# A change to a kernel

A Trainium2 kernel in Tile. Each change is traced through the code before it is run; then its result is given, and at the end why.

## The inputs

From the reference program:

~~~python
D_MODEL = 1024
BATCH = 1
SEQ = 512
DEPTH = 1
N_META = 16
BLOCK = 128
PAD_FRONT = BLOCK - N_META
N_HEADS = 8
QK_NOPE = 64
QK_ROPE = 32
V_DIM = 64
Q_LORA = 256
KV_LORA = 128
ROPE_THETA = 10000.0
ATTN_SCALE = (QK_NOPE + QK_ROPE) ** -0.5
ATTN_WIDTH = N_HEADS * V_DIM
CONV_DIM = 512
CONV_GROUPS = 8
CONV_W = 3
MIX_WIDTH = ATTN_WIDTH + CONV_DIM
IN_COLS = Q_LORA + KV_LORA + QK_ROPE + 3 * CONV_DIM
SPLITS = [Q_LORA, Q_LORA + KV_LORA, Q_LORA + KV_LORA + QK_ROPE,
          Q_LORA + KV_LORA + QK_ROPE + CONV_DIM, Q_LORA + KV_LORA + QK_ROPE + 2 * CONV_DIM]
N_GROUPS = 4
EXPERTS_PER_GROUP = 8
N_EXPERTS = N_GROUPS * EXPERTS_PER_GROUP
TOP_K = 2
D_FF = 256
EPS = 1e-6
NEG_INF = -1e30
kernel_name = "hymba_mla_shortconv_hier_moe"
_drawn_inputs = setup_inputs
def setup_inputs(seed: int = 0) -> dict:
    key = jax.random.key(seed)
    ks = jax.random.split(key, 32)
    f32 = jnp.float32
    def nrm(k, shape, fan_in):
        return jax.random.normal(k, shape, f32) * (fan_in ** -0.5)
    def gain(k, shape):
        return 1.0 + 0.05 * jax.random.normal(k, shape, f32)
    L = DEPTH
    return {
        "x": jax.random.normal(ks[0], (BATCH, SEQ, D_MODEL), f32),
        "positions": jnp.broadcast_to(jnp.arange(SEQ, dtype=jnp.int32), (BATCH, SEQ)),
        "meta_tokens": jax.random.normal(ks[1], (N_META, D_MODEL), f32),
        "pre_mix_norm": gain(ks[2], (L, D_MODEL)),
        "w_in": nrm(ks[3], (L, D_MODEL, IN_COLS), D_MODEL),
        "q_norm": gain(ks[4], (L, Q_LORA)),
        "w_uq": nrm(ks[5], (L, Q_LORA, N_HEADS * (QK_NOPE + QK_ROPE)), Q_LORA),
        "kv_norm": gain(ks[6], (L, KV_LORA)),
        "w_ukv": nrm(ks[7], (L, KV_LORA, N_HEADS * (QK_NOPE + V_DIM)), KV_LORA),
        "conv_w": nrm(ks[8], (L, CONV_W, CONV_DIM), CONV_W),
        "attn_out_norm": gain(ks[9], (L, ATTN_WIDTH)),
        "conv_out_norm": gain(ks[10], (L, CONV_DIM)),
        "w_out": nrm(ks[11], (L, MIX_WIDTH, D_MODEL), MIX_WIDTH),
        "post_mix_norm": gain(ks[12], (L, D_MODEL)),
        "pre_ffn_norm": gain(ks[13], (L, D_MODEL)),
        "w_group_router": nrm(ks[14], (L, D_MODEL, N_GROUPS), D_MODEL),
        "b_group_router": 0.01 * jax.random.normal(ks[15], (L, N_GROUPS), f32),
        "w_expert_router": nrm(ks[16], (L, D_MODEL, N_EXPERTS), D_MODEL),
        "b_expert_router": 0.01 * jax.random.normal(ks[17], (L, N_EXPERTS), f32),
        "w_gate": nrm(ks[18], (L, N_EXPERTS, D_MODEL, D_FF), D_MODEL),
        "w_up": nrm(ks[19], (L, N_EXPERTS, D_MODEL, D_FF), D_MODEL),
        "w_down": nrm(ks[20], (L, N_EXPERTS, D_FF, D_MODEL), D_FF),
        "w_sh_gate": nrm(ks[21], (L, D_MODEL, D_FF), D_MODEL),
        "w_sh_up": nrm(ks[22], (L, D_MODEL, D_FF), D_MODEL),
        "w_sh_down": nrm(ks[23], (L, D_FF, D_MODEL), D_FF),
        "post_ffn_norm": gain(ks[24], (L, D_MODEL)),
    }
def setup_inputs(seed=0):
    import zlib
    import numpy as np
    out = dict(_drawn_inputs(seed))
    spreads = {}
    factors = {'b_group_router': 82.935, 'b_expert_router': 3.627}
    for name, (base, spread) in spreads.items():
        noise = np.random.default_rng([zlib.crc32(name.encode()), seed]).standard_normal(out[name].shape)
        drawn = base * np.exp(spread * noise) if base else spread * noise
        out[name] = __import__('jax').numpy.asarray(drawn.astype(out[name].dtype))
    for name, factor in factors.items():
        out[name] = (out[name] * factor).astype(out[name].dtype)
    return out
~~~

## The kernel

This version passes the check below. Parts that the changes do not touch are left out, as marked.

~~~python
from contextlib import ExitStack
import concourse.bass as bass
import concourse.tile as tile
from concourse import mybir
from concourse.bass import ds
from concourse._compat import with_exitstack
F32 = mybir.dt.float32
F32R = mybir.dt.float32r
BF = mybir.dt.bfloat16
I32 = mybir.dt.int32
AF = mybir.ActivationFunctionType
OP = mybir.AluOpType
AX = mybir.AxisListType
ENG = mybir.EngineType
IOA = bass.IndirectOffsetOnAxis
P = 128
D = 1024
NT = 4
H = 8
SEQ = 512
NMETA = 16
EPS = 1e-6
SCALE = float((64 + 32) ** -0.5)
NE = 32
NP = NE // 2
CAP = 64
BIG = 2048
NEG = -1.0e30
NSLOT = 25
SW = 2056
HLPAIRS = ((0, 0), (0, 1), (1, 0))
INF = float("inf")
NBANK = 8
WARM = 20
AHEAD = 3
OUT_M = 7
K_WO = 1
CONV_FIRST = 10
GLAT = 9.0
W_IDLE = 2.0
LOOK = 3
LAST_EARLY = ()
S_AT = 2
INJ = (1, 2, 3)
F_ALT = (1, 2)
S_GO = 2
P_ROUTER = 0
P_ROUTE = 1
G_POOL = 6
LAT = 0.13
LAT_FROM_PE = 0.28
LAT_TO_PE = 0.2
GROUPS = ((0, 2), (2, 4))
POOL_M = 4
PE_PAIRS = 3
class Progress:
    def __init__(self):
        self.t = dict.fromkeys(("PE", "DVE", "ACT", "POOL", "SP", "DMA"), 0.0)
        self.seen = {}
# ... lines 60 to 73 left out
    def when(self, ap, write=False, eng="PE"):
        name, lo, hi, p0, p1 = self.span(ap)
        t = 0.0
        for a, b, q0, q1, end, w, e in self.seen.get(name, ()):
            if (w or write) and a < hi and lo < b and q0 < p1 and p0 < q1:
                if e != eng:
                    end += LAT_FROM_PE if e == "PE" else LAT_TO_PE if eng == "PE" else LAT
                elif e != "PE" and not write:
                    end += LAT
                t = max(t, end)
        return t
    def mark(self, ap, end, write, eng=None):
        name, lo, hi, p0, p1 = self.span(ap)
        old = self.seen.get(name, [])
        if write:
            old = [r for r in old if not (lo <= r[0] and r[1] <= hi and p0 <= r[2] and r[3] <= p1)]
        self.seen[name] = old[-60:] + [(lo, hi, p0, p1, end, write, eng)]
    def last(self, tile):
        return max([r[4] for r in self.seen.get(tile.name, ())], default=0.0)
    def cost(self, eng, op, outs, ins):
        n = max(q.free_size() for q in outs + ins)
        psum = any(q.space == bass.MemoryType.PSUM for q in outs + ins)
        if eng == "ACT":
            return 0.06 + n / 1200
        if eng == "POOL":
            return 0.13 + n * (0.0008 if op in ("memset", "iota") else 0.0023 if n > 16 else 0.18)
        if op == "reciprocal":
            return 0.06 + n * 0.006
        fast = op in ("tensor_copy", "tensor_scalar", "memset") and not psum
        return 0.065 + n / (1920 if fast else 960)
    def note(self, eng, op, a, k, cost=None):
        def ap(q):
            return hasattr(q, "tensor") and hasattr(q, "ap")
# ... lines 107 to 119 left out
        by = "DMA" if "dma" in op else eng
# ... lines 121 to 134 left out
    def __init__(self, real, name, progress):
        self.real, self.name, self.progress = real, name, progress
    def __getattr__(self, op):
        f = getattr(self.real, op)
        def call(*a, **k):
            r = f(*a, **k)
            self.progress.note(self.name, op, a, k)
            return r
        return call
@with_exitstack
def hymba_kernel(ctx: ExitStack, tc: tile.TileContext, xT, xmT, x, meta, cpk, pos, wqkv, wconv, wuq, wukv,
                 wout, we, g_mix, g_ffn, g_post, wr, br, out):
    nc = tc.nc
    cp = ctx.enter_context(tc.tile_pool(name="cp", bufs=1))
    wk = ctx.enter_context(tc.tile_pool(name="wk", bufs=2))
    sl = ctx.enter_context(tc.tile_pool(name="sl", bufs=NSLOT))
    pp = ctx.enter_context(tc.tile_pool(name="pp", bufs=NBANK, space=bass.MemoryType.PSUM))
    dr = ctx.enter_context(tc.tile_pool(name="dr", bufs=1, space=bass.MemoryType.DRAM))
    ctx.enter_context(tc.manual_schedule())
    PR = Progress()
    V, S, G, Y = (Engine(e, n, PR) for e, n in ((nc.vector, "DVE"), (nc.scalar, "ACT"), (nc.gpsimd, "POOL"),
                                                (nc.sync, "SP")))
    T = nc.tensor
# ... lines 158 to 163 left out
    def slot(name, dt=F32):
        assert Slots.avail, (name, list(Slots.have))
        t = sl.tile([P, SW], dt, name=name, tag="w")
        PR.mark(t, Slots.avail.pop(0), True)
        return t
    def pump():
        while Slots.want and len(Slots.avail) >= len(Slots.want[0][0]):
            names, dt, box = Slots.want.pop(0)
            box.extend(slot(n, dt) for n in names)
        while not Slots.want and Slots.queue and len(Slots.avail) > (Slots.keep if Slots.queue[0][3] is None else 1):
            if Slots.queue[0][3] and not Slots.queue[0][3]():
                break
            name, src, n, _ = Slots.queue.pop(0)
            t = slot(f"ld {name}")
            Y.dma_start(t[:, :n] if len(src.shape) == 2 else t[:, :n].rearrange("p (q d) -> p q d", q=2), src)
            Slots.have[name] = t
    def rel(*tiles):
        Slots.avail += [PR.last(t) for t in tiles]
        pump()
    def keep(n):
        Slots.keep = n
        pump()
    def take(names, *tiles):
        Slots.avail += [PR.last(t) for t in tiles]
        r = [slot(n) for n in names]
        pump()
        return r
    def reserve(*names, dt=F32):
        box = []
        Slots.want.append((names, dt, box))
        pump()
        return box
    def got(name):
        if name not in Slots.have:
            raise RuntimeError(f"{name} is not loaded: free {len(Slots.avail)}, keep {Slots.keep}")
        return Slots.have.pop(name)
    banks = []
    held = []
    def done(t):
        if t in held:
            return INF
        r = PR.seen.get(t.name, ())
        w = max([q[4] for q in r if q[5]], default=0.0)
        e = max([q[4] for q in r if not q[5]], default=-1.0)
        return e if e >= w else INF
    def bank(name):
        t = pp.tile([P, 512], F32, name=name, tag="ps")
        if len(banks) >= NBANK:
            old = min(banks, key=done)
            assert done(old) < INF, (name, [b.name for b in banks])
            PR.mark(t, done(old), True)
            banks.remove(old)
        banks.append(t)
        return t
    def small(shape, name, dt=F32, bufs=1):
        return wk.tile(shape, dt, name=name, bufs=bufs)
    work = []
    def spawn(gen, prio):
        work.append([prio, len(work), None, gen])
        work.sort(key=lambda w: w[0])
    def run(until=None):
        while work and not (until and until()):
# ... lines 226 to 240 left out
            except StopIteration:
                work.remove(best)
    def at(*aps):
        return lambda: max(PR.when(a) for a in aps)
    def free_bank(n=1):
        def f():
            if len(banks) + n <= NBANK:
                return 0.0
            return sorted(done(b) for b in banks)[len(banks) + n - NBANK - 1]
        return f
    def room(n):
        return lambda: 0.0 if len(Slots.avail) >= n else INF
    def loaded(*names):
        return lambda: 0.0 if all(n in Slots.have for n in names) else INF
    def flag(d, *names):
        return lambda: 0.0 if all(n in d for n in names) else INF
    def idle(*eng, early=0.5):
        return lambda: max(PR.t[e] for e in eng) - early
    def every(*needs):
        return lambda: max(f() for f in needs)
    def pe(f, cost, o, *ins, **kw):
        f(o, *ins, **kw)
        PR.note("PE", "mm", (o,) + ins, {}, cost)
    def mm(o, l, r, **kw):
        n = r.free_size()
        cost = max(4 * n / 2400, 0.19) if r.dtype == F32 else max(n / 2400, 0.107 if r.dtype == F32R else 0.055)
        pe(T.matmul, cost, o, l, r, **kw)
    def mm3(o, l, r, start=True, stop=True):
        for n, (a, b) in enumerate(HLPAIRS):
            mm(o, l[a], r[b], start=(start and n == 0), stop=(stop and n == 2))
    def cols(o, l, r, n, **kw):
        pe(T.matmul, max(4 * r.free_size() / 2400, 0.19) / n, o, l, r, **kw)
    def tr(o, i, idn=None):
        pe(T.transpose, 0.107, o, i, ident if idn is None else idn)
    def copy(o, i):
        n = o.free_size()
        if max(PR.t["ACT"], PR.t["PE"]) + 0.06 + n / 1200 <= max(PR.t["DVE"], PR.t["PE"]) + 0.065 + n / 960:
            S.activation(o, i, AF.Copy)
        else:
            V.tensor_copy(o, i)
    cv = {"m": 0}
    rt = {}
    t_d = dr.tile([SEQ, D], F32, name="t_d")
    h_d = dr.tile([SEQ, D], F32, name="h_d")
    y_d = dr.tile([2 * SEQ, D], F32, name="y_d")
    XW = 514
    ck = cp.tile([P, cpk.shape[1]], F32, name="ck")
    G_PRE, G_Q, G_KV, G_AO, G_CO, C_W = 0, 8, 10, 11, 15, 19
    posi = cp.tile([P, NT], I32, name="posi")
# ... lines 290 to 310 left out
    def queue_load(name, src, n=2048, ok=None):
        Slots.queue.append((name, src, n, ok))
# ... lines 313 to 348 left out
    onesb = cp.tile([P, P], BF, name="onesb")
    V.memset(onesb, 1.0)
    ident = cp.tile([P, P], F32, name="ident")
    V.tensor_scalar(ident, jp, 0.0, None, op0=OP.is_equal)
    identb = cp.tile([P, P], BF, name="identb")
    V.tensor_copy(identb, ident)
    maskb = cp.tile([P, P], BF, name="maskb")
    V.tensor_scalar(maskb, jp, 0.0, NEG, op0=OP.is_gt, op1=OP.mult)
    upb = cp.tile([P, P], BF, name="upb")
    V.tensor_scalar(upb, jp, 0.0, None, op0=OP.is_gt)
    ones = cp.tile([P, 1], F32, name="ones")
    G.memset(ones, 1.0)
    neghalf = cp.tile([P, 16], F32, name="neghalf")
    G.memset(neghalf, -0.5)
    iop = cp.tile([P, P], F32, name="iop")
    G.iota(iop, pattern=[[1, P]], base=0, channel_multiplier=0, allow_small_or_imprecise_dtypes=True)
    offs = cp.tile([P, NT], F32, name="offs")
    G.iota(offs, pattern=[[-P, NT]], base=0, channel_multiplier=0, allow_small_or_imprecise_dtypes=True)
    pcol = cp.tile([P, 1], F32, name="pcol")
    G.iota(pcol, pattern=[[0, 1]], base=0, channel_multiplier=1, allow_small_or_imprecise_dtypes=True)
    tcol = cp.tile([P, NT], F32, name="tcol")
    G.iota(tcol, pattern=[[1, NT]], base=-BIG // P, channel_multiplier=0, allow_small_or_imprecise_dtypes=True)
    invf = cp.tile([P, 16], F32, name="invf")
# ... lines 372 to 374 left out
    sgn = cp.tile([P, NE], F32, name="sgn")
    G.memset(sgn[:, :NP], -1.0)
    G.memset(sgn[:, NP:], 1.0)
    desc = cp.tile([P, NE], F32, name="desc")
    G.iota(desc, pattern=[[-1, NE]], base=NE, channel_multiplier=0, allow_small_or_imprecise_dtypes=True)
    val = cp.tile([P, 2, NT, 2], F32, name="val")
    G.iota(val[:, :, :, 0], pattern=[[0, 2], [P, NT]], base=-BIG, channel_multiplier=1,
           allow_small_or_imprecise_dtypes=True)
    def rstd(o, ssq, invd):
        n = ssq.free_size()
        v = small([P, 16], "rst", bufs=4)
        V.tensor_scalar(v[:, :n], ssq, invd, EPS, op0=OP.mult, op1=OP.add)
        G.tensor_tensor(o, v[:, :n], neghalf[:, :n], op=OP.pow)
    def split_half(raw, q, name, g=None, lo=None):
        t = slot(name, F32R)
        src, hi = raw[:, q * 1024:(q + 1) * 1024], t.bitcast(F32)[:, :1024]
        if g is None:
            S.activation(t[:, :1024], src, AF.Copy)
            lo = lo or (V if PR.t["DVE"] + 1.2 < PR.t["POOL"] + 2.4 else G)
            lo.tensor_tensor(t[:, 1024:2048], src, hi, op=OP.subtract)
        else:
            S.activation(t[:, :1024], src, AF.Copy, scale=g)
            V.scalar_tensor_tensor(t[:, 1024:2048], src, g, hi, op0=OP.mult, op1=OP.subtract)
        return t
    kvs = slot("kvs", F32R)
    xmhl = kvs[:, 1280:1536].rearrange("p (a k m) -> p a k m", a=2, k=8)
    def xk(k, hl):
        return (xh, xl)[hl][k // 4][:, (k % 4) * XW:(k % 4 + 1) * XW]
    def wqk(k, hl):
        return (wqh, wql)[hl][k // 4][:, (k % 4) * 416:(k % 4 + 1) * 416]
# ... lines 405 to 408 left out
    for k in range(8):
        i, o = k // 4, (k % 4) * XW
        g = ck[:, G_PRE + k:G_PRE + k + 1]
        if k < 2 or k % 2 == 0:
            w0, w1 = (k % 4) * 416, (k % 4 + (1 if k < 2 else 2)) * 416
            S.activation(wqh[i][:, w0:w1], wq[i][:, w0:w1], AF.Copy)
            V.tensor_sub(wql[i][:, w0:w1], wq[i][:, w0:w1], wqh[i].bitcast(F32)[:, w0:w1])
        S.activation(xk(k, 0), xr[i][:, o:o + XW], AF.Copy, scale=g)
        V.scalar_tensor_tensor(xk(k, 1), xr[i][:, o:o + XW], g, xk(k, 0).bitcast(F32),
                               op0=OP.mult, op1=OP.subtract)
# ... lines 419 to 427 left out
    ssc = cp.tile([P, NT], F32, name="ssc")
    rc = cp.tile([P, NT], F32, name="rc")
    conv_w, conv_raw = {}, {}
    def conv_split(m):
        if m % 2 == 0:
            conv_raw[m // 2] = got(f"conv{m // 2}")
        conv_w[m] = split_half(conv_raw[m // 2], m % 2, "cw", lo=None if m >= POOL_M else V)
        if m % 2 == 1:
            rel(conv_raw[m // 2])
    def conv_split_gen():
        for m in range(2, 12):
            yield lambda: (INF if m > cv["m"] + AHEAD or not Slots.avail or
                           (m % 2 == 0 and f"conv{m // 2}" not in Slots.have) else
                           max(PR.t["ACT"] - 0.5, PR.when(Slots.have[f"conv{m // 2}"]) if m % 2 == 0 else 0.0))
            conv_split(m)
    def conv_gen():
# ... lines 444 to 447 left out
        for f in range(4):
            cw = [ck[:, C_W + 3 * f + q:C_W + 3 * f + q + 1] for q in range(3)]
            for kind in range(3):
# ... lines 451 to 472 left out
                elif kind == 2:
                    V.tensor_tensor(gbS, ps[0], R[:, 0, 2:514], op=OP.mult)
                    V.tensor_tensor(cvt, gbS, y, op=OP.mult)
                    o = slice(f * 512, (f + 1) * 512)
                    S.activation(cv["h"][:, o], cvt, AF.Copy)
                    V.tensor_tensor(cv["l"][:, o], cvt, cv["h"].bitcast(F32)[:, o], op=OP.subtract)
                    S.activation(gbS if f else sqa, cvt, AF.Square)
# ... lines 480 to 484 left out
        ps = bank("pss")
# ... lines 486 to 491 left out
    ssx = cp.tile([P, 16], F32, name="ssx")
# ... lines 493 to 498 left out
    r = cp.tile([P, 5], F32, name="r")
# ... lines 500 to 502 left out
    R = e2[:, 0:2 * XW].rearrange("p (a n) -> p a n", a=2)
# ... lines 504 to 516 left out
    def kh(h):
        return kT[h // 4][:, (h % 4) * 512:(h % 4 + 1) * 512]
    def qh(h):
        return qT[h // 4][:, (h % 4) * 512:(h % 4 + 1) * 512]
    def r_gen():
        yield at(r)
        tr(pqm[:, 256:256 + NMETA], r[:NMETA, 4:5].to_broadcast([NMETA, P]), ident[:NMETA, :NMETA])
        pr = bank("pr")
        for t in range(NT):
            tr(pr[:, t * P:(t + 1) * P], r[:, t:t + 1].to_broadcast([P, P]))
        V.tensor_copy(R[:, 0, 0:2], pqm[:, 270:272])
        V.tensor_copy(R[:, 0, 2:514], pr)
        V.tensor_tensor(R[:, 1], R[:, 0], R[:, 0], op=OP.mult)
        cv["R"] = True
    def krot_gen():
        for h in range(1, H):
            yield idle("POOL")
            G.tensor_copy(kh(h)[64:128], kh(0)[64:128])
        cv["krot"] = True
    def low_gen():
# ... lines 537 to 556 left out
        for t in range(NT):
            V.tensor_scalar(ct[:, t * 384 + 256:t * 384 + 384], pq[t][:, 256:384], rq[:, 4 + t:5 + t], None,
                            op0=OP.mult)
            V.tensor_scalar(kp[:, t, :], pq[t][:, 384:416], r[:, t:t + 1], None, op0=OP.mult)
            S.activation(ct[:, t * 384:t * 384 + 256], pq[t][:, :256], AF.Copy, scale=rq[:, t:t + 1])
        V.tensor_scalar(ctm[:NMETA], pqm[:NMETA, :128], rq[:NMETA, 8:9], None, op0=OP.mult)
        V.tensor_scalar(kp[:NMETA, 4, :], pqm[:NMETA, 128:160], r[:NMETA, 4:5], None, op0=OP.mult)
        yield every(at(ct), free_bank(2))
        pk = bank("pk")
        for t in range(NT):
            tr(pk[:, t * P:(t + 1) * P], ct[:, t * 384 + 256:t * 384 + 384])
        S.activation(kvT[:, 0], pk, AF.Copy)
        V.tensor_tensor(kvT[:, 1], pk, kvs.bitcast(F32)[:, 0:512], op=OP.subtract)
        pkm = bank("pkm")
# ... lines 571 to 578 left out
        for q in range(2):
            yield free_bank()
            pcq = bank("pcq")
            for t in range(NT):
                tr(pcq[:, t * P:(t + 1) * P], ct[:, t * 384 + q * P:t * 384 + (q + 1) * P])
            S.activation(cT[:, q * 512:(q + 1) * 512], pcq, AF.Copy)
            V.tensor_tensor(cT[:, (2 + q) * 512:(3 + q) * 512], pcq, cT.bitcast(F32)[:, q * 512:(q + 1) * 512],
                            op=OP.subtract)
# ... lines 587 to 609 left out
        ps = bank("pvm")
# ... lines 611 to 635 left out
        PI = 3.1415925
# ... lines 637 to 666 left out
        for t in range(NT):
            tr(pkr[:, t * P:(t + 1) * P], krp[:, t, :])
        S.activation(kh(0)[64:128], pkr[64:128], AF.Copy)
        spawn(krot_gen(), 1)
        yield free_bank(2)
# ... lines 672 to 675 left out
        for t in range(NT):
            tr(pcs[:, t * P:(t + 1) * P], tab[:, t, :])
        S.activation(csT[64:128], pcs[64:128], AF.Copy)
        yield every(room(2), at(csT, *uq), free_bank(2))
        qT.extend(slot(f"qT{i}") for i in range(2))
        for h in range(H):
            yield free_bank()
            ps = bank("pqh")
            for k in range(2):
                mm3(ps, [uq[k][:, a * 1024 + h * P:a * 1024 + (h + 1) * P] for a in range(2)],
                    [cT[:, (2 * b + k) * 512:(2 * b + k + 1) * 512] for b in range(2)], k == 0, k == 1)
            S.activation(qh(h)[0:64], ps[0:64], AF.Copy, scale=SCALE)
            V.tensor_tensor(qh(h)[64:128], ps[64:128], csT[64:128], op=OP.mult)
            cv["q", h] = True
# ... lines 690 to 694 left out
        ps = bank("psm")
# ... lines 696 to 711 left out
    nmm = cp.tile([P, NT, 8], F32, name="nmm")
    steps = [(c, h) for c in range(NT) for h in range(H)]
    OUTP, stat, PTS, A = {}, {}, {}, {}
    sst = cp.tile([P, NT, 4], F32, name="sst")
    def pt(i):
        return A["p"][:, (i % LOOK) * 512:(i % LOOK) * 512 + (steps[i][0] + 1) * P]
# ... lines 718 to 720 left out
        ps = bank("pS")
# ... lines 722 to 737 left out
    def ptr(i):
        c, h = steps[i]
        n = (c + 1) * P
        ps = bank("pT")
        for b in range(c + 1):
            tr(ps[:, b * P:(b + 1) * P], pt(i)[:, b * P:(b + 1) * P])
        PTS[i] = A["t"][:, (i % 4) * 512:(i % 4) * 512 + n]
        copy(PTS[i], ps[:, :n])
    def pv(i):
        c, h = steps[i]
        if h == 0:
            OUTP[c] = bank("pO")
        for b in range(c + 1):
            for q in range(2):
                cols(OUTP[c][q * 64:(q + 1) * 64, (h // 2) * P:(h // 2 + 1) * P],
                     vt[0][:, b * 512 + (h + q) * 64:b * 512 + (h + q + 1) * 64], PTS[i + q][:, b * P:(b + 1) * P], 2,
                     start=(h == 0 and b == 0), stop=False, skip_group_check=True)
    def attn_gen():
        yield every(flag(cv, "meta", "krot"), room(4), lambda: 0.0 if cv["m"] >= CONV_FIRST else INF)
        G.memset(sel.bitcast(F32), 0.0)
        for q in range(4):
            Y.dma_start(y_d[q * 256:(q + 1) * 256, :].rearrange("(p a) (b n) -> p (a b) n", a=2, n=SEQ),
                        sel.bitcast(F32)[:, None, :].to_broadcast([P, 4, SEQ]))
        A["a"], A["b"] = slot("att"), slot("att2")
        A["t"], A["p"] = A["a"], A["b"][:, 0:1536]
        A["ac"], A["m"] = A["b"][:, 1536:2048], m1[:, 1792:1792 + P]
        A["mg"] = [slot("mgh", F32R), slot("mgl", F32R)]
        for i in range(LOOK):
            yield free_bank()
            qk(i)
        for i, (c, h) in enumerate(steps):
            yield every(at(pt(i)), free_bank())
            ptr(i)
            if i + LOOK < len(steps):
                if steps[i + LOOK][1] == H - 1 and steps[i + LOOK][0]:
                    yield flag(cv, ("fin", steps[i + LOOK][0] - 1))
                yield free_bank()
                qk(i + LOOK)
            if h % 2 == 0 and i:
                yield every(at(PTS[i - 2], PTS[i - 1]), free_bank())
                pv(i - 2)
                if h == 0:
                    spawn(finish(c - 1), 1)
        yield at(PTS[i - 1], PTS[i])
        pv(i - 1)
        rel(*kT, *qT, *vt, A["a"])
        cv["att"] = True
        spawn(finish(NT - 1), 1)
    def finish(c):
# ... lines 787 to 789 left out
        for i in range(4):
            tr(pb[:, i * P:(i + 1) * P], ac[:, i * P:(i + 1) * P])
        S.activation(ac, pb, AF.Copy)
        pb = bank("pmT")
        tr(pb[:, :P], SMs[:, c].rearrange("p h m -> p (h m)"))
# ... lines 795 to 800 left out
        o = slice(c * 512, (c + 1) * 512)
        S.activation(mg[0][:, o], ac, AF.Copy)
        V.tensor_tensor(mg[1][:, o], ac, mg[0].bitcast(F32)[:, o], op=OP.subtract)
        S.activation(ac, ac, AF.Square)
# ... lines 805 to 807 left out
        ps = bank("pas")
        mm(ps[:, :1], pmT, ones, start=True, stop=True)
        rstd(sst[:, c, 0:1], ps[:, :1], 1.0 / 512)
        cv["fin", c] = True
        if c == NT - 1:
            rel(A["b"])
# ... lines 814 to 835 left out
    def mix(c):
        return mixs[c // 2][:, (c % 2) * D:(c % 2 + 1) * D]
    def conv_out_gen():
# ... lines 839 to 841 left out
        for c in range(NT):
            for half in range(2):
# ... lines 844 to 850 left out
                yield flag(cv, "rc")
                S.activation(mix(c)[:, half * 512:(half + 1) * 512], ps, AF.Copy, scale=rc[:, c:c + 1])
            cv["co", c] = True
        tTs.extend(take(["tT0", "tT1"], *(wo[k] for k in range(4, 8)), cv["h"], cv["l"]))
# ... lines 855 to 857 left out
    brt = cp.tile([P, 1], F32, name="brt")
    Y.dma_start(brt, br)
    two = cp.tile([P, 36], F32, name="two")
    V.tensor_tensor(two, ident[:, 0:36], ident[:, 64:100], op=OP.add)
    late = {}
    def tT(k, a, b):
        return tTs[k // 4][:, (k % 4) * 512 + a:(k % 4) * 512 + b]
    def tt(c):
        return late[f"x{c // 2}"][:, (c % 2) * D:(c % 2 + 1) * D]
    def attn_out_gen(c, mg):
# ... lines 868 to 873 left out
        for half in range(2):
            yield free_bank()
            ps = bank("pao")
            for k in range(4):
                mm3(ps, [mg[a][:, k * P:(k + 1) * P] for a in range(2)],
                    [wo[k][:, b * 1024 + half * 512:b * 1024 + (half + 1) * 512] for b in range(2)], k == 0, k == 3)
                yield
            yield flag(cv, ("fin", c))
            o = slice(half * 512, (half + 1) * 512)
            V.scalar_tensor_tensor(m[:, o], ps, sst[:, c, 0:1], m[:, o], op0=OP.mult, op1=OP.add)
# ... lines 884 to 896 left out
        S.activation(junk, m, AF.Square, accum_out=ss[:, 3:4])
# ... lines 898 to 904 left out
    def router_gen(c):
        for q in range(2):
# ... lines 907 to 910 left out
            S.activation(tTs[q][:, :2048].rearrange("p (k n) -> p k n", k=4)[:, :, c * P:(c + 1) * P],
                         ps.rearrange("p (k n) -> p k n", k=4), AF.Copy)
        cv["tT", c] = True
        if "lg" not in rt:
            yield free_bank()
            rt["lg"] = bank("plg")
            held.append(rt["lg"])
        yield every(at(*(tT(k, c * P, (c + 1) * P) for k in (0, 4))), free_bank())
        ps = bank("plT")
# ... lines 920 to 933 left out
    sh = {}
    def acc(c):
        return sh["out"][c // 2][:, (c % 2) * D:(c % 2 + 1) * D]
    def shared_gen():
        yield loaded((NE, 0), (NE, 1))
        w = [got((NE, i)) for i in range(2)]
        for c in range(NT):
# ... lines 941 to 950 left out
            hs_ = sh["hs"]
            S.activation(hs_[:, c * 512:(c + 1) * 512], ps, AF.Copy)
        yield flag(cv, ("lg", NT - 1))
        rel(*w, *tTs)
# ... lines 955 to 964 left out
        for c in range(NT):
            for half in range(2):
                yield free_bank(2)
                ps = bank("psd")
                for f in range(2):
                    mm(ps, hs[:, c, f, 1], wd[:, half * 1024 + f * 512:half * 1024 + (f + 1) * 512],
                       start=f == 0, stop=f == 1)
                copy(acc(c)[:, half * 512:(half + 1) * 512], ps)
        rel(hs_, wd)
        sh["done"] = True
    rowp = cp.tile([P, 2, NT], F32, name="rowp")
    rowb = cp.tile([P, 2, NT], F32, name="rowb")
    cnt = cp.tile([P, NE], F32, name="cnt")
    idx = cp.tile([P, NP], I32, name="idx")
    sidx = cp.tile([P, NP], I32, name="sidx")
    tok = cp.tile([P, NT, NP], F32, name="tok")
    wgt = cp.tile([P, NP], F32, name="wgt")
    sel = cp.tile([P, SEQ], F32R, name="sel")
    def route():
# ... lines 984 to 986 left out
        def tmp(*shape, dt=F32):
            n, w = 1, 2 if dt == BF else 1
            for q in shape:
                n *= q
            v = (rs.bitcast(BF) if dt == BF else rs)[:, w * pos_[0]:w * pos_[0] + n]
            pos_[0] += n // w
            assert pos_[0] <= 1920
            d = "abcd"[:len(shape)]
            return v if len(shape) == 1 else v.rearrange(f"p ({' '.join(d)}) -> p {' '.join(d)}",
                                                         **dict(zip(d, shape[:-1])))
# ... lines 997 to 1003 left out
        for a, b in GROUPS:
# ... lines 1005 to 1011 left out
            def eq(o, src, m, op=OP.is_equal, by=None):
                k = src.shape[2]
                if n == 1 and by is None:
                    V.tensor_scalar(o[:, 0], src[:, 0], m, None, op0=op)
                elif n == 1:
                    V.scalar_tensor_tensor(o[:, 0], src[:, 0], m, by, op0=op, op1=OP.mult)
                else:
                    V.tensor_tensor(o, src, m[:, :, None].to_broadcast([P, n, k]), op=op)
                    if by is not None:
                        V.tensor_tensor(o, o, by[:, None, :].to_broadcast([P, n, k]), op=OP.mult)
            def best(e, x, src, m, by):
                V.tensor_reduce(m, src, axis=AX.X, op=OP.max)
                eq(e, src, m, by=by)
                V.tensor_reduce(x, e, axis=AX.X, op=OP.max)
# ... lines 1026 to 1041 left out
            if pps is None:
                yield free_bank(2)
                pps, ptb = bank("pps"), bank("ptb")
                held.extend((pps, ptb))
            yield at(oh[:, :, c])
            for q in range(a, b):
# ... lines 1048 to 1056 left out
            if b == NT:
                held.remove(rt["lg"])
                rt["exp"] = True
            yield wait()
# ... lines 1061 to 1118 left out
        V.tensor_copy(cnt, pps[:, NT * NE:(NT + 1) * NE])
        del held[:]
        spawn(pairs_gen(), 5)
        yield idle("DVE")
        overflow_tables()
        rel(rs)
    xg, ov, fin = [], {}, {}
    def gather(j):
        G.indirect_dma_start(out=xg[j % 2], out_offset=None, in_=t_d, in_offset=IOA(ap=idx[:, j:j + 1], axis=0),
                             bounds_check=SEQ - 1, oob_is_err=False)
    def xpose(src, dst):
        for q in range(2):
            ps = bank("pxt")
            for k in range(4):
                tr(ps[:, k * P:(k + 1) * P], src[:, (4 * q + k) * P:(4 * q + k + 1) * P])
            S.activation(dst[:, q * 512:(q + 1) * 512], ps, AF.Copy)
    def hidden(ps, w, sg, hd):
        S.activation(sg, ps[:, :256], AF.Silu)
        V.scalar_tensor_tensor(hd, sg, w, ps[:, 256:], op0=OP.mult, op1=OP.mult)
    def hidden_t(hd, ht):
        ps = bank("pht")
        for f in range(2):
            tr(ps[:, f * P:(f + 1) * P], hd[:, f * P:(f + 1) * P])
        S.activation(ht, ps[:, :256], AF.Copy)
    HALF = [slice(half * 512, (half + 1) * 512) for half in range(2)]
    def y_out(ps, y, o):
        S.activation(y[:, o], ps, AF.Copy)
        V.tensor_tensor(y[:, D + o.start:D + o.stop], ps, y.bitcast(F32)[:, o], op=OP.subtract)
    def combine(y, sel, o, c, first=False):
        ps = bank("pcb")[:, :o.stop - o.start]
        for a in range(2):
            mm(ps, sel[:, c * P:(c + 1) * P], y[:, a * D + o.start:a * D + o.stop], start=a == 0, stop=a == 1)
        t = acc(c)[:, o]
        if first:
            copy(t, ps)
        else:
            V.tensor_tensor(t, ps, t, op=OP.add)
    def col2(ps, l, r, start, stop):
        for q in range(2):
            cols(ps[q * 64:(q + 1) * 64], l[:, q * 64:(q + 1) * 64], r[q], 2, start=start, stop=stop)
    def overflow_tables():
        rs = rt["rs"]
        nt = rs[:, 0:NE]
        t1 = rs[:, NE:2 * NE]
        inc = [rs[:, (2 + q) * NE:(3 + q) * NE] for q in range(2)]
        V.tensor_scalar(nt, cnt, float(CAP), None, op0=OP.is_gt)
        for q in range(1, 4):
            V.tensor_scalar(t1, cnt, float(CAP + 128 * q), None, op0=OP.is_gt)
            V.tensor_add(nt, nt, t1)
        src = nt
        for n, s in enumerate((1, 2, 4, 8, 16)):
            dst = inc[n % 2]
            V.tensor_copy(dst[:, :s], src[:, :s])
            V.tensor_add(dst[:, s:], src[:, s:], src[:, :NE - s])
            src = dst
        base = inc[1]
        V.tensor_sub(base, src, nt)
        novf = cp.tile([P, 1], I32, name="novf")
        V.tensor_copy(novf, src[:, NE - 1:NE])
        it = rs[:, 4 * NE:4 * NE + 16]
        V.tensor_copy(it, iop[:, 0:16])
        a3 = rs[:, 256:768].rearrange("p (i e) -> p i e", i=16)
        b3 = rs[:, 768:1280].rearrange("p (i e) -> p i e", i=16)
        itb = it[:, :, None].to_broadcast([P, 16, NE])
        V.tensor_tensor(a3, itb, base[:, None, :].to_broadcast([P, 16, NE]), op=OP.is_ge)
        V.tensor_tensor(b3, itb, src[:, None, :].to_broadcast([P, 16, NE]), op=OP.is_lt)
        V.tensor_tensor(a3, a3, b3, op=OP.mult)
        V.tensor_tensor(a3, a3, iop[:, None, 0:NE].to_broadcast([P, 16, NE]), op=OP.mult)
        ef = rs[:, 1280:1296]
        V.tensor_reduce(ef, a3, axis=AX.X, op=OP.add)
        eid = cp.tile([P, 16], I32, name="eid")
        V.tensor_copy(eid, ef)
        code = cp.tile([P, 8], F32, name="code")
        o3 = rs[:, 1296:1552].rearrange("p (q e) -> p q e", q=8)
        V.tensor_tensor(o3, rt["oh"].rearrange("p k c e -> p (k c) e"), base[:, None, :].to_broadcast([P, 8, NE]),
                        op=OP.mult)
        V.tensor_reduce(code, o3, axis=AX.X, op=OP.add)
        pk8 = rs[:, 1560:1568]
        V.tensor_scalar(pk8, rowb.rearrange("p k c -> p (k c)"), 2.0, 1.0 - 2 * CAP, op0=OP.mult, op1=OP.add)
        V.tensor_mul(pk8, pk8, rowp.rearrange("p k c -> p (k c)"))
        V.scalar_tensor_tensor(code, code, 128.0, pk8, op0=OP.mult, op1=OP.add)
        V.tensor_scalar(code, code, float(1 - CAP), None, op0=OP.add)
        g8 = rs[:, 1552:1560]
        V.tensor_scalar(g8, pk8, float(CAP), None, op0=OP.is_ge)
        V.tensor_mul(code, code, g8)
        V.tensor_scalar(code, code, -1.0, None, op0=OP.add)
        ov.update(novf=novf, eid=eid, code=code)
    def overflow():
        n = nc.values_load(ov["novf"][0:1, 0:1], min_val=0, max_val=16)
        with tc.If(n > 0):
            with tc.For_i(0, n, 1) as i:
                overflow_tile(i)
            post_again()
    def overflow_tile(i):
        e = nc.values_load(ov["eid"][0:1, ds(i, 1)], engines=(ENG.SP,), min_val=0, max_val=NE - 1)
        w = [slot(f"ow{q}") for q in range(3)]
        for q in range(3):
            Y.dma_start(w[q][:, :2048], we[ds(e, 1), q].rearrange("a p d -> (a p) d"))
        lx, lzf = slot("lx"), slot("lz")
        xgo, xto = lx[:, 0:D], lx[:, D:2 * D]
        for q in range(8):
            V.tensor_scalar(lzf[:, q * P:(q + 1) * P], iop, ov["code"][:, q:q + 1], None, op0=OP.is_equal)
        V.memset(xgo, 0.0)
        ps = bank("pov")
        for q in range(8):
            mm(ps[:, :2], lzf[:, q * P:(q + 1) * P], val.rearrange("p k c v -> p (k c) v")[:, q],
               start=q == 0, stop=q == 7)
        em = small([P, 2], "oem")
        io = small([P, 1], "oio", I32)
        V.tensor_scalar(io, ps[:, 0:1], float(BIG), None, op0=OP.add)
        V.tensor_scalar(em[:, 0:1], ps[:, 0:1], float(BIG), None, op0=OP.add)
        V.tensor_copy(em[:, 1:2], ps[:, 1:2])
        V.tensor_scalar(ov["code"], ov["code"], -128.0, None, op0=OP.add)
        G.indirect_dma_start(out=xgo, out_offset=None, in_=t_d, in_offset=IOA(ap=io, axis=0),
                             bounds_check=SEQ - 1, oob_is_err=False)
        for c in range(NT):
            V.tensor_scalar(sel[:, c * P:(c + 1) * P], iop, float(P * c), em[:, 0:1], op0=OP.add, op1=OP.is_equal)
        xpose(xgo, xto)
        ps = bank("pog")
        for k in range(8):
            mm(ps, xto[:, k * P:(k + 1) * P], w[k // 4][:, (k % 4) * 512:(k % 4 + 1) * 512],
               start=k == 0, stop=k == 7)
        hidden(ps, em[:, 1:2], lzf[:, 0:256], lzf[:, 256:512])
        hidden_t(lzf[:, 256:512], lzf[:, 512:768])
        pd = [bank("pod") for _ in range(2)]
        for half in range(2):
            for f in range(2):
                mm(pd[half], lzf[:, 512 + f * P:512 + (f + 1) * P],
                   w[2][:, half * 1024 + f * 512:half * 1024 + (f + 1) * 512], start=f == 0, stop=f == 1)
        for half in range(2):
            y_out(pd[half], rt["ys"], HALF[half])
        for half in range(2):
            for c in range(NT):
                combine(rt["ys"], sel, HALF[half], c)
        rel(*w, lx, lzf)
    def post_again():
        gp, tm = fin["gp"], fin["tm"]
        ss, rf = small([P, 2 * NT], "oss"), small([P, NT], "rf")
        jk = rt["jk"]
        for q in range(2):
            Y.dma_start(tm[q][:, :2 * D].rearrange("p (q d) -> p q d", q=2),
                        h_d[q * 256:(q + 1) * 256, :].rearrange("(q p) d -> p q d", p=P))
        for c in range(NT):
            for q in range(2):
                S.activation(jk, acc(c)[:, HALF[q]], AF.Square, accum_out=ss[:, q * NT + c:q * NT + c + 1])
        V.tensor_tensor(ss[:, :NT], ss[:, :NT], ss[:, NT:], op=OP.add)
        rstd(rf, ss[:, :NT], 1.0 / D)
        for c in range(NT):
            h = tm[c // 2][:, c % 2 * D:(c % 2 + 1) * D]
            G.tensor_tensor(acc(c), acc(c), gp[:, :D], op=OP.mult)
            V.scalar_tensor_tensor(h, acc(c), rf[:, c:c + 1], h, op0=OP.mult, op1=OP.add)
            Y.dma_start(out[c * P:(c + 1) * P, :], h)
    def pairs_gen():
        box = reserve("wk")
        yield lambda: 0.0 if box else INF
        rt["wk"] = wk_ = box[0]
        rt["jk"] = wk_.bitcast(BF)[:, 3584:3584 + 512]
        yb, ys, box = None, None, reserve("yb")
        xt_ = wk_[:, :D]
        sg, hd, ht = (wk_[:, D + q * 256:D + (q + 1) * 256] for q in range(3))
        yield every(at(xg[0]), free_bank(2))
# ... lines 1280 to 1282 left out
        for j, es in enumerate(pairs):
# ... lines 1284 to 1306 left out
            if j > first:
                yield flag(sh, "done")
                for c in range(NT):
                    yield every(at(ys), free_bank())
                    combine(ys, sel, HALF[0], c)
            yield every(at(hd), free_bank())
            hidden_t(hd, ht)
            if j > first:
                for c in range(NT):
                    yield free_bank()
                    combine(ys, sel, HALF[1], c)
            if j >= first:
                V.tensor_tensor(sel.rearrange("p (c n) -> p c n", c=NT), iop[:, None, :].to_broadcast([P, NT, P]),
# ... lines 1320 to 1331 left out
            for half in range(2):
                ps = down(half, ht, [t[:, half * D:(half + 1) * D] for t in w])
                if j >= first:
                    y_out(ps, ys, HALF[half])
                else:
                    o = yb[:, j % 2 * D:(j % 2 + 1) * D][:, HALF[half]]
                    if half:
                        V.tensor_copy(o, ps)
                    else:
                        S.activation(o, ps, AF.Copy)
            rel(*w)
            if j < first:
# ... lines 1344 to 1346 left out
    def send(j, y):
        G.indirect_dma_start(out=y_d, out_offset=IOA(ap=sidx[:, j:j + 1], axis=0), in_=y, in_offset=None,
                             bounds_check=2 * SEQ - 1, oob_is_err=False)
    def down(half, ht, w):
        ps = bank("pdn")
        for f in range(2):
            col2(ps, ht[:, f * P:(f + 1) * P], [w[q][:, f * 512:(f + 1) * 512] for q in range(2)], f == 0, f == 1)
        return ps
    def last_gen():
        ys, ht = rt["ys"], rt["wk"][:, D + 512:D + 768]
        ss, rf = small([P, 2 * NT], "ssf"), small([P, NT], "rf")
        var = small([P, 2 * NT], "var")
        tm = reserve("tm0", "tm1")
        yield every(loaded("gp"), flag(sh, "done"), lambda: 0.0 if len(tm) == 2 else INF)
        gp = got("gp")
        fin.update(gp=gp, tm=tm)
        pa = {}
        def tmc(c, o=slice(0, D)):
            return tm[c // 2][:, c % 2 * D:(c % 2 + 1) * D][:, o]
        for c in range(NT):
            yield loaded(f"kk{c}")
            kk = got(f"kk{c}")
            for k in range(2):
                V.tensor_tensor(acc(c), acc(c), kk[:, k * D:(k + 1) * D], op=OP.add)
            rel(kk)
            if c in INJ:
                for half in range(2):
                    yield every(at(acc(c)[:, HALF[half]]), free_bank())
                    pa[c, half] = bank("pca")
                    held.append(pa[c, half])
                    mm(pa[c, half], ident, acc(c)[:, HALF[half]], start=True, stop=False)
        def part(c, q):
            a = pa.get((c, q))
            v = acc(c)[:, HALF[q]] if a is None else a
            S.activation(rt["jk"], v, AF.Square, accum_out=ss[:, 2 * c + q:2 * c + q + 1])
            (G if a is None else V).tensor_tensor(tmc(c, HALF[q]), v, gp[:, HALF[q]], op=OP.mult)
        def post(c):
            v, rc_ = var[:, 2 * c:2 * c + 2], rf[:, c:c + 1]
            V.tensor_scalar(v[:, 0:1], ss[:, 2 * c:2 * c + 1], 1.0 / D, EPS, op0=OP.mult, op1=OP.add)
            V.scalar_tensor_tensor(v[:, 1:2], ss[:, 2 * c + 1:2 * c + 2], 1.0 / D, v[:, 0:1], op0=OP.mult, op1=OP.add)
            G.tensor_tensor(rc_, v[:, 1:2], neghalf[:, 0:1], op=OP.pow)
        def store(c):
            rc_, h = rf[:, c:c + 1], hb[c // 2][:, c % 2 * D:(c % 2 + 1) * D]
            for q in HALF:
                if c in F_ALT and q is HALF[0]:
                    S.activation(tmc(c, q), tmc(c, q), AF.Copy, scale=rc_)
                    G.tensor_tensor(h[:, q], tmc(c, q), h[:, q], op=OP.add)
                else:
                    V.scalar_tensor_tensor(h[:, q], tmc(c, q), rc_, h[:, q], op0=OP.mult, op1=OP.add)
            for q in HALF[::-1] if c in F_ALT else HALF:
                Y.dma_start(out[c * P:(c + 1) * P, q], h[:, q])
        for half in range(2):
            o = HALF[half]
            yield every(loaded(("dn", half)), free_bank())
            w = got(("dn", half))
            yield at(w, ht)
            y_out(down(half, ht, [w[:, :D], w[:, D:2 * D]]), ys, o)
            rel(w)
            if half:
                yield loaded("hb0", "hb1")
                hb = [got("hb0"), got("hb1")]
            for c in range(NT):
                yield every(at(ys[:, o], ys[:, D + o.start:D + o.stop]), free_bank())
                if c in INJ:
                    for q in range(2):
                        mm(pa[c, half], sel[:, c * P:(c + 1) * P], ys[:, q * D + o.start:q * D + o.stop], start=False,
                           stop=q == 1)
                else:
                    combine(ys, sel, o, c)
                part(c, half)
                if half:
                    post(c)
                if half and c:
                    store(c - 1)
        store(NT - 1)
        for c in INJ:
            for q in range(2):
                S.activation(acc(c)[:, HALF[q]], pa[c, q], AF.Copy)
                held.remove(pa[c, q])
    spawn(r_gen(), 0)
    spawn(low_gen(), 1)
    spawn(attn_gen(), 2)
    spawn(conv_split_gen(), 2)
    spawn(out_split_gen(), 3)
    spawn(conv_gen(), 6)
    spawn(conv_out_gen(), 3)
    spawn(route(), P_ROUTE)
    spawn(shared_gen(), 8)
    run()
    overflow()
    return None
def _layout(i):
    import numpy as np
    def cols(w):
        k, n = w.shape
        return np.ascontiguousarray(w.reshape(k // 128, 128, n).transpose(1, 0, 2).reshape(128, -1))
    def feat(g):
        return g.reshape(-1, 128).T
    a = {k: np.asarray(v) for k, v in i.items()}
    x = a["x"][0]
    w_in = a["w_in"][0]
    o = {}
    o["xT"] = cols(np.ascontiguousarray(np.concatenate([a["meta_tokens"][14:16], x]).T))
    o["xmT"] = cols(np.ascontiguousarray(a["meta_tokens"].T))
    o["x"] = np.ascontiguousarray(x)
    o["meta"] = np.ascontiguousarray(a["meta_tokens"])
    cw = a["conv_w"][0].reshape(3, 4, 128).transpose(2, 1, 0).reshape(128, 12)
    o["cpk"] = np.ascontiguousarray(np.concatenate(
        [feat(a["pre_mix_norm"][0]), feat(a["q_norm"][0]), feat(a["kv_norm"][0]), feat(a["attn_out_norm"][0]),
         feat(a["conv_out_norm"][0]), cw], axis=1))
    o["pos"] = np.ascontiguousarray(a["positions"][0].reshape(4, 128).T)
    o["wqkv"] = cols(w_in[:, :416])
    gb, gc, xi = (w_in[:, 416 + 512 * n:928 + 512 * n] for n in range(3))
    tiles = [cols(w[:, f * 128:(f + 1) * 128]) for f in range(4) for w in (gc, xi, gb)]
    o["wconv"] = np.ascontiguousarray(np.stack([np.concatenate(tiles[2 * n:2 * n + 2], axis=1) for n in range(6)]))
    wu = a["w_uq"][0].reshape(256, 8, 96)
    o["wuq"] = cols(np.ascontiguousarray(np.concatenate([wu, wu[:, :, 80:96], wu[:, :, 64:80]], axis=2)
                                         .reshape(256, 1024)))
    wv = a["w_ukv"][0].reshape(128, 8, 128)
    o["wukv"] = np.ascontiguousarray(np.concatenate([wv[:, :, :64].reshape(128, 512), wv[:, :, 64:].reshape(128, 512)],
                                                    axis=1))
    o["wout"] = cols(a["w_out"][0])
    we = np.empty((33, 3, 128, 2048), a["w_gate"].dtype)
    for src, e in ((("w_gate", "w_up", "w_down"), slice(0, 32)), (("w_sh_gate", "w_sh_up", "w_sh_down"), slice(32, 33))):
        g, u, d = (a[n][0] if e.start == 0 else a[n] for n in src)
        n = g.shape[0]
        v = we[e, :2].reshape(n, 2, 128, 4, 2, 256)
        v[:, :, :, :, 0] = g.reshape(n, 2, 4, 128, 256).transpose(0, 1, 3, 2, 4)
        v[:, :, :, :, 1] = u.reshape(n, 2, 4, 128, 256).transpose(0, 1, 3, 2, 4)
        we[e, :2] = v.reshape(n, 2, 128, 2048)
        we[e, 2] = d.reshape(n, 2, 128, 2, 512).transpose(0, 2, 3, 1, 4).reshape(n, 128, 2048)
    o["we"] = we
    for k, n in (("g_mix", "post_mix_norm"), ("g_ffn", "pre_ffn_norm"), ("g_post", "post_ffn_norm")):
        o[k] = np.ascontiguousarray(a[n][0])
    r = np.zeros((1024, 64), a["w_group_router"].dtype)
    r[:, :4], r[:, 4:36] = a["w_group_router"][0], a["w_expert_router"][0]
    o["wr"] = cols(r)
    o["br"] = np.zeros((128, 1), a["b_group_router"].dtype)
    o["br"][:4, 0], o["br"][4:36, 0] = a["b_group_router"][0], a["b_expert_router"][0]
    return o
_ORDER = ["xT", "xmT", "x", "meta", "cpk", "pos", "wqkv", "wconv", "wuq", "wukv", "wout", "we", "g_mix", "g_ffn",
          "g_post", "wr", "br"]
def kernel(**inputs):
    import numpy as _np
    import concourse.bacc as _bacc
    import concourse.tile as _tile
    from concourse import mybir as _mybir
    from concourse.bass_utils import run_bass_kernel_spmd as _run
    nc = _bacc.Bacc("TRN2", target_bir_lowering=False, num_devices=1)
    lay = _layout(inputs)
    arrays, args = {}, []
    for name in _ORDER:
        arrays[f"in_{name}_dram"] = lay[name]
        args.append(nc.dram_tensor(f"in_{name}_dram", lay[name].shape, _mybir.dt.from_np(lay[name].dtype),
                                   kind="ExternalInput").ap())
    args.append(nc.dram_tensor("out_0_dram", (SEQ, D), _mybir.dt.float32, kind="ExternalOutput").ap())
# ... lines 1503 to 1507 left out
~~~

## The check

Each version is built for the chip and then run in the instruction-level simulator with its race detector on. The run must end, and the outputs must be finite and agree with the reference within bounds. A version can fail by a data race, a semaphore race, a deadlock, NaN or inf, wrong values, a read of memory that it has not written, or a refusal by the build. The simulator fills memory that was never written with NaN and refuses most reads of bytes that still belong to an earlier tile. Tile gives a tile its slot at its first write; tiles of one tag take their slots in the order in which the code first writes them, while other ready work may be reordered; a deadlock over slots is found when the kernel is built.

## Change 1, to the kernel above

~~~diff
--- before.py
+++ after.py
@@ -1419,10 +1419,9 @@
                 if half and c:
                     store(c - 1)
         store(NT - 1)
-        for c in INJ:
-            for q in range(2):
-                S.activation(acc(c)[:, HALF[q]], pa[c, q], AF.Copy)
-                held.remove(pa[c, q])
+        for (c, q), a in pa.items():
+            S.activation(acc(c)[:, HALF[q]], a, AF.Copy)
+            held.remove(a)
     spawn(r_gen(), 0)
     spawn(low_gen(), 1)
     spawn(attn_gen(), 2)
~~~

### Trace

1. The diff has one hunk, at the end of `last_gen`. The nested loop `for c in INJ: for q in range(2):` with `pa[c, q]` becomes `for (c, q), a in pa.items():`. The body keeps one `S.activation(acc(c)[:, HALF[q]], a, AF.Copy)` and one `held.remove(a)`. Touched: the PSUM tiles in `pa` (tag "ps"), the SBUF slices `acc(c)[:, HALF[q]]`, and the Python list `held`. No semaphore, pool tag or shape is named.

2. Contents of `pa`. It is made by `pa = {}` inside `last_gen` and filled at one printed place: `pa[c, half] = bank("pca")`, under `if c in INJ`, in `for c in range(NT)` then `for half in range(2)`. With `INJ = (1, 2, 3)`: c=0 adds nothing; c=1 adds (1,0), (1,1); c=2 adds (2,0), (2,1); c=3 adds (3,0), (3,1). That makes six keys. `part` reads with `pa.get((c, q))`, which inserts nothing.

3. Order of iteration. A Python dict yields keys by insertion: (1,0), (1,1), (2,0), (2,1), (3,0), (3,1). The old loop gave c=1 q=0, c=1 q=1, c=2 q=0, c=2 q=1, c=3 q=0, c=3 q=1. First trip: c=1, q=0, `acc(1)[:, 0:512]` from the bank of (1,0). Middle trip: (2,1), `acc(2)[:, 512:1024]`. Last: (3,1), `acc(3)[:, 512:1024]`. The two sequences agree member by member.

4. Does iteration fail because the dict changes size? The body calls `S.activation` and `held.remove(a)`; `held` is a separate list, and `pa` is not written. No yield stands in the loop, so no other generator runs between trips. The dict keeps its six entries.

5. Name rebinding: can `c`, `q` or `a` as loop variables of `last_gen` disturb the closures? `part(c, q)` and `post(c)` take parameters and `part` assigns its own local `a`. `store(c)` has its own `c` and its own `q` in `for q in HALF`. `tmc(c, o)` has a parameter too. `half`, `o` and `w` are untouched. The old loop also bound `c` and `q` in the same scope; the new name `a` in `last_gen` is read by no nested function as a free variable: `part`'s `a` is made local by `a = pa.get((c, q))`. This closes the scoping question.

6. Does `held.remove(a)` pick the same object? `pa[c, half] = bank("pca")` followed by `held.append(pa[c, half])` stores the identical object. `list.remove` compares identity first, then equality; `t in held` in `done` relies on the same comparison. Given the same object in the same order, the removal acts as before. A `del held[:]` in `route` could empty the list if it ran after the appends, but that is on both versions alike; the diff moves no yield, so the relative order does not alter.

7. Is each operand legal and written? `a` is a tile `[P, 512]` F32, a PSUM tile read by ScalarE; the Trainium skill's PSUM page allows ScalarE to read PSUM. The destination is 512 F32 columns in SBUF. Writers of `a`: the `ident` matmul with `start=True`, then for each half two matmuls with `start=False`, the last `stop=True` at q == 1. All precede `store(NT - 1)`, hence precede the copy. The trip over c in the half loops covers c=1..3 in both halves, so all six banks are complete.

8. Does something else read the bank at the same time? `part` reads it by `S.activation(..., Square)` on ScalarE and by `V.tensor_tensor` on VectorE. The PSUM page calls simultaneous access by two engines to one bank and quadrant a collision, so the VectorE read must be ordered with the ScalarE copy. The copies are issued under the same tile handles, and Tile orders same-bank accesses by two engines within a tensor. The handle passed, `a`, is the tile itself, exactly what `pa[c, q]` evaluated to.

9. Consumers: `combine` in `overflow_tile` and then `post_again` read `acc(c)` in `overflow`, after `run()`. Both need the full sum in acc(1..3); six copies supply both halves of each. acc(0) is updated through `combine`. No wait was removed: the deleted lines held no yield. The left-out parts of `run` and `pairs_gen` bear on neither loop's content.

10. Weighing: the hunk emits the same six ScalarE copies, same sources and destinations, same order. The riskiest access is the ScalarE read of `a` into `acc(c)[:, HALF[q]]`; it is closed by the sole insertion line `pa[c, half] = bank("pca")` under `if c in INJ`, whose nesting equals the old loop's. No fault found; the instruction stream should be unchanged and the version is expected to pass.

Verdict before the run: it passes the check (chance of passing: 98 in 100).

### Result

The version passed the check.

## Why change 1 passed

A near version deadlocked:

~~~text
DeadlockException: Deadlock detected!
Tile pov_3894 (needed by I-3855, BassTileLoopBlock from kernel.py::1212) is waiting for a slot of tag 'ps' of pool 'pp' (bufs=8); only 6 of that tag's slots are held (by pca_3738, pca_3740, pca_3744, pca_3746, pca_3750, pca_3752), but this control-flow block can't start until as many are free as its body uses.
If the tiles on a line above must be live at the same time, raise bufs= for their tag or give some of them another tag.
  line 1503, in kernel: with _tile.TileContext(nc) as tc:
~~~

From that version to this one:

~~~diff
--- before.py
+++ after.py
@@ -1207,7 +1207,4 @@
         n = nc.values_load(ov["novf"][0:1, 0:1], min_val=0, max_val=16)
         with tc.If(n > 0):
-            for (c, q), a in fin["pa"].items():
-                S.activation(acc(c)[:, HALF[q]], a, AF.Copy)
-                held.remove(a)
             with tc.For_i(0, n, 1) as i:
                 overflow_tile(i)
@@ -1423,5 +1420,7 @@
                     store(c - 1)
         store(NT - 1)
-        fin["pa"] = pa
+        for (c, q), a in pa.items():
+            S.activation(acc(c)[:, HALF[q]], a, AF.Copy)
+            held.remove(a)
     spawn(r_gen(), 0)
     spawn(low_gen(), 1)
~~~

The place that could break is where the six injected banks are let go. `INJ = (1, 2, 3)` times two halves gives six "pca" tiles out of `NBANK = 8`. Their last reads must be emitted before the outer `tc.If` block of `overflow()` begins. In this version the copies `S.activation(acc(c)[:, HALF[q]], a, AF.Copy)` stand at the end of `last_gen`, right after `store(NT - 1)`, so they are issued during `run()`, ahead of `overflow()`. The dict `pa` holds the same six tiles, in the same order, as the replaced `for c in INJ` loop.

The near version stored `fin["pa"] = pa` there and copied inside `with tc.If(n > 0):`, before the `For_i`. Its message says that six "ps" slots are held by six pca tiles, while the loop block "can't start until as many are free as its body uses". Two free slots remained. `overflow_tile` asks for "pov", two "pxt", "pog", "pht", two "pod" and "pcb" banks, more than two. The rule, as the message puts it for this loop block: it can't start until as many of the tag's slots are free as its body uses. Likely the copies inside the `If` left the six tiles' releases too late for the nested loop; the message does not show the release itself.

On a chip. No chip run of this version is shown, and a pass in the simulator leaves that open.

The trace in hindsight. Steps 2, 3 and 6 decided it: one insertion site, six keys in the old order, the same tile objects, hence the same six copies. Step 9 named `overflow` after `run()` but only for the values in `acc`; it did not ask whether the six banks are free before the loop block, the risk that the near version met.

Step 7's "each half two matmuls with `start=False`" is loose, not false: each bank `pa[c, half]` gets one `ident` matmul and two `start=False` matmuls in its own half only, so three in all if read per bank; the words stand on that reading. On step 6's remark on `del held[:]`: the pass settles that every `held.remove(a)` found its tile.

To carry over. When PSUM copies that end a tile's life are moved or rewritten near an `If` or loop block, check that they are still emitted before the outermost such block, and count the tag's slots left free against those the body uses.
